# A change to a kernel

A Trainium2 kernel in raw Bass. Each change is traced through the code before it is run; then its result is given, and at the end why.

## The inputs

From the reference program:

~~~python
D_MODEL = 1024
BATCH = 1
SEQ = 1024
DEPTH = 1
HEAD_DIM = 64
N_HEADS_DIL = D_MODEL // (2 * HEAD_DIM)
N_HEADS_NA = D_MODEL // (2 * HEAD_DIM)
WIDTH_DIL = N_HEADS_DIL * HEAD_DIM
WIDTH_NA = N_HEADS_NA * HEAD_DIM
MIX_WIDTH = WIDTH_DIL + WIDTH_NA
DIL_PATTERNS = ((128, 1), (512, 4), (2048, 16))
DIL_BLOCK = 64
GRID_W = 64
NA_WIN_ROWS = 8
NA_WIN_COLS = 16
NA_Q_ROWS = 4
NA_Q_COLS = 16
NA_K_COLS = 32
N_GROUPS = 4
EXPERTS_PER_GROUP = 4
N_EXPERTS = N_GROUPS * EXPERTS_PER_GROUP
TOP_K_EXPERT = 2
D_EXPERT = 256
RMS_EPS = 1e-6
NEG_INF = -1e30
D_MIX = D_MODEL
EPS = 1e-6
GLA_HEADS = 4
GLA_DV_TOTAL = D_MIX // 2
GLA_DK_TOTAL = GLA_DV_TOTAL // 2
GLA_DK = GLA_DK_TOTAL // GLA_HEADS
GLA_DV = GLA_DV_TOTAL // GLA_HEADS
GLA_LOW_RANK = 16
GLA_GATE_NORM = 16.0
GLA_CHUNK = 64
S5_WIDTH = D_MIX // 4
S5_GROUP = 16
S5_GROUPS = S5_WIDTH // S5_GROUP
S5_STATE = 64
S5_DT_MIN = 1e-3
S5_DT_MAX = 1e-1
RG_WIDTH = D_MIX // 4
RG_HEADS = 4
RG_HEAD_DIM = RG_WIDTH // RG_HEADS
def setup_inputs(seed=0):
    out = dict(first_inputs(seed))
    for name, value in second_inputs(seed + 1).items():
        if name != "x":
            out[name + "_2"] = value
    return out
def setup_inputs(seed=0):
    import zlib
    import numpy as np
    out = dict(_drawn_inputs(seed))
    spreads = {}
    factors = {'b_group': 5.342,
     'b_router': 3.451,
     's5_lambda_re_2': 200.0,
     's5_lambda_im_2': 34.92,
     's5_log_dt_2': 30.344,
     's5_c_re_2': 21.416,
     's5_b_re_2': 8.0,
     's5_b_im_2': 8.0,
     's5_c_im_2': 8.0}
    for name, (base, spread) in spreads.items():
        noise = np.random.default_rng([zlib.crc32(name.encode()), seed]).standard_normal(out[name].shape)
        drawn = base * np.exp(spread * noise) if base else spread * noise
        out[name] = __import__('jax').numpy.asarray(drawn.astype(out[name].dtype))
    for name, factor in factors.items():
        out[name] = (out[name] * factor).astype(out[name].dtype)
    return out
~~~

## The kernel

This version passes the check below. Parts that the changes do not touch are left out, as marked.

~~~python
import concourse.bass as bass
from concourse import mybir
from contextlib import ExitStack
import numpy as np
P = 128
S = 1024
D = 1024
NT = D // P
HALF = 512
DH = 64
NH = 16
NEG = -1e30
EPS = 1e-6
SLOTS = 4
RING = 4
STRIP = 1920
NF, NI = 7 * P, 5 * P
N_EXP, N_GRP, EPG = 16, 4, 4
F_EXP = 256
NBLK = 2 * S // P + N_EXP - 1
# ... lines 21 to 26 stand in the diff
_at = 0
for _name, _n in (("norm_mix", 8), ("g_out", 8), ("norm_ffn", 8), ("norm_final", 8), ("attn_norm", 8),
                  ("gk_bias", 2), ("gla_norm", 1), ("lam_re", 8), ("lam_im", 8), ("log_dt", 8), ("s5_d", 2),
                  ("b_glu", 2), ("s5_norm", 2), ("rg_w", 8), ("rg_cb", 2), ("rg_ba", 2), ("rg_bx", 2),
                  ("rg_lam", 2), ("rg_norm", 2), ("mlp_norm", 8), ("ff_w", 3 * FF), ("ff_cb", FF), ("final_norm", 8)):
# ... lines 32 to 43 left out
def build(nc, xT, params, w_in, w_out, w_moe, w_in2, w_out2, w_up, w_down, dil_strip, na_strip, s5_b, s5_c, out):
    f32, i32, u32 = mybir.dt.float32, mybir.dt.int32, mybir.dt.uint32
    ALU, ACT, AX = mybir.AluOpType, mybir.ActivationFunctionType, mybir.AxisListType
    x_slots = nc.dram_tensor("x_slots", (NBLK * P, D), f32, kind="Internal").ap()
    y_slots = nc.dram_tensor("y_slots", (NBLK * P, D), f32, kind="Internal").ap()
    ctx = ExitStack()
    with ctx:
        def sb(name, shape, dt=f32):
# ... lines 52 to 60 stand in the diff
        s5p = sb("s5p", [P, 26, 8])
        sp4 = sb("sp4", [P, 2])
        epsc = sb("epsc", [P, 1])
        negm = sb("negm", [P, 4])
        den = sb("den", [P, 4])
# ... lines 66 to 71 stand in the diff
            return cst[:, MCOLS[name] + c:MCOLS[name] + c + n]
        ones, ident = mat("ones"), mat("ident")
        mix_ones = ones
        w_loaded = [sem(f"w_loaded{i}") for i in range(RING)]
        mm_done = sem("mm_done")
        x_loaded = [sem(f"x_loaded{i}") for i in range(4)]
        cst_loaded = sem("cst_loaded")
        strip_loaded = [sem(f"strip_loaded{i}") for i in range(2)]
        x_again = sem("x_again")
        s5_loaded = sem("s5_loaded")
        zero_set, slots_zeroed, x_scattered = sem("zero_set"), sem("slots_zeroed"), sem("x_scattered")
        expert_dma = [sem(f"expert_dma{i}") for i in range(XBUF)]
        expert_loaded, blocks_done = sem("expert_loaded"), sem("blocks_done")
        block_loaded = [sem(f"block_loaded{i}") for i in range(2)]
        y_stored = [sem(f"y_stored{i}") for i in range(3)]
        y_gathered = [sem(f"y_gathered{i}") for i in range(4)]
        member_ready, rank_read, dispatch_ready, xtm_ready = (
            sem("member_ready"), sem("rank_read"), sem("dispatch_ready"), sem("xtm_ready"))
        xT_ready, up_ready, hT_ready, y_ready, ysum_ready = (
            sem("xT_ready"), sem("up_ready"), sem("hT_ready"), sem("y_ready"), sem("ysum_ready"))
        ysum_added = sem("ysum_added")
# ... lines 93 to 98 stand in the diff
        h_ready = sem("h_ready")
        gdiff_ready, gexp_done, tdiff_ready, texp_done = (
            sem("gdiff_ready"), sem("gexp_done"), sem("tdiff_ready"), sem("texp_done"))
        silu_ready = sem("silu_ready")
        in2_ready = sem("in2_ready")
        qz_ready, onep_ready, s5v_ready, pool_link, s5c_ready = (sem(n) for n in ("qz_ready", "onep_ready", "s5v_ready", "pool_link", "s5c_ready"))
        conv_ready, gates_ready, tanh_ready, root_ready, ggate_ready, rg_ready = (
            sem("conv_ready"), sem("gates_ready"), sem("tanh_ready"), sem("root_ready"), sem("ggate_ready"), sem("rg_ready"))
        s5b_ready, s5bT_ready, s5x_ready, s5y_ready, s5g_ready, s5s_ready, s5_ready = (
            sem("s5b_ready"), sem("s5bT_ready"), sem("s5x_ready"), sem("s5y_ready"), sem("s5g_ready"), sem("s5s_ready"), sem("s5_ready"))
        s5in_ready, gk_biased, gexps_used, decay_ready, gk_abs, gk_exp, gk_ln, bc_ready, gexps, gprods, klT_ready, state_ready, intra_ready, o_ready, gsilu, gla_ready = (
            sem(n) for n in ("s5in_ready", "gk_biased", "gexps_used", "decay_ready", "gk_abs", "gk_exp", "gk_ln", "bc_ready", "gexps", "gprods", "klT_ready", "state_ready",
                             "intra_ready", "o_ready", "gsilu", "gla_ready"))
        conv0_ready, conv1_ready, gelu_ready, ffact_ready = (
            sem("conv0_ready"), sem("conv1_ready"), sem("gelu_ready"), sem("ffact_ready"))
        dve_link, act_link = sem("dve_link"), sem("act_link")
# ... lines 115 to 125 stand in the diff
            return at[0] - k
        norms = []
        sq_base = [0]
# ... lines 129 to 144 stand in the diff
        use_s, use_t, use_o = {}, {}, {}
        for t in range(NU + LAG_O):
            if t < NU:
                use_s[t] = take(1)
            if 0 <= t - LAG_T < NU:
# ... lines 150 to 157 stand in the diff
        P_XTM = take(8)
        P_RANK = take(1)
        use_x, use_g, use_y, use_h = {}, {}, {}, {}
        for t in range(NBLK + 2):
            for lag, of in ((0, use_x), (1, use_g), (2, use_y), (1, use_h)):
                if 0 <= t - lag < NBLK:
                    of[t - lag] = take(1)
        P_YSUM = take(8)
# ... lines 166 to 186 left out
        P_KLT = take(2)
        P_KV = take(8)
        P_SC = take(4)
        P_O = []
        n_gla = []
        for h in range(4):
# ... lines 193 to 201 stand in the diff
        for u in range(NU):
            emptied[use_s[u]], emptied[use_t[u]], emptied[use_o[u]] = (scores_ready, u + 1), (pT_ready, u + 1), (heads_done, u + 1)
        emptied[P_ROUTE], emptied[P_RANK] = (gdiff_ready, 1), (rank_read, 1)
        for b in range(NBLK):
            emptied[use_x[b]], emptied[use_g[b]] = (xT_ready, b + 1), (up_ready, b + 1)
            emptied[use_h[b]], emptied[use_y[b]] = (hT_ready, b + 1), (y_ready, b + 1)
        for m in range(8):
            emptied[P_OUT + m] = (h_ready, m + 1)
# ... lines 210 to 216 stand in the diff
        for m in range(19):
            emptied[MAIN[m]] = (in2_ready, m + 1)
        for m in range(2):
            emptied[P_S5T + m] = (s5bT_ready, m + 1)
            emptied[P_GLU + m] = (s5s_ready, m + 1)
            emptied[P_GK + m] = (gk_biased, m + 1)
            emptied[P_KLT + m] = (klT_ready, m + 1)
        for m in range(4):
            emptied[P_RG[m]] = (gates_ready, m + 1)
# ... lines 226 to 236 stand in the diff
            return W[:, p0:p0 + 2, :]
        EC, ES, TA, TB = [Wp[19], Wp[21]], [Wp[20], Wp[22]], Wp[23], Wp[24]
# ... lines 239 to 245 stand in the diff
              "w2": (368, 8), "t4": (376, 32), "v4b": (408, 32), "c4": (440, 32), "tm": (472, 8), "gs": (480, 8),
              "t5": (488, 32), "nblk": (520, 16), "ends": (536, 16), "start": (552, 16), "fe": (568, NBLK), "fq": (600, NBLK),
              "s1": (640, 128), "s2": (768, 128), "member": (896, 128), "p1": (1024, 8), "p2": (1032, 8),
              "p1i": (1040, 8), "p2i": (1048, 8), "wait_i": (1056, NBLK), "page_i": (1088, NBLK), "ends_i": (1120, 16),
              "tot": (1152, 128), "base": (1280, 144), "cmp": (1424, 16 * NBLK), "ntok": (1936, 16)}
        routing = W[:, 8:10, :].rearrange("p a b -> p (a b)")
# ... lines 252 to 260 left out
        xw = W[:, 13:13 + XBUF * XPG, :].rearrange("p a b -> p (a b)")
        YG = [Wp[13 + i] for i in range(4)]
        @block.sync
        def _(sp):
            def experts():
                for e in range(N_EXP):
                    if e == 0:
                        sp.wait_ge(mm_done, done(use_o[NU - 1]))
                        sp.wait_ge(heads_done, NU)
                    if e == 2:
                        sp.wait_ge(mm_done, done(P_RANK - 1))
                    if e >= XBUF:
                        if e == XBUF:
                            sp.wait_ge(dispatch_ready, 1)
                        sp.wait_ge(blocks_done, sp.value_load(R("ends_i")[0:1, e - XBUF:e - XBUF + 1].bitcast(i32), min_val=1, max_val=NBLK + 1))
                    sp.dma_start(xw[:, (e % XBUF) * XPG * S:(e % XBUF + 1) * XPG * S], w_moe[e]).then_inc(expert_dma[e % XBUF], 16)
                    if e >= 1:
                        sp.wait_ge(expert_dma[(e - 1) % XBUF], 16 * ((e - 1) // XBUF + 1))
                        sp.sem_inc(expert_loaded, 1)
                sp.wait_ge(expert_dma[(N_EXP - 1) % XBUF], 16 * ((N_EXP - 1) // XBUF + 1))
                sp.sem_inc(expert_loaded, 1)
            for i in range(4):
                sp.dma_start(hT[:, 2 * i:2 * i + 2, :], xT[:, 2 * i:2 * i + 2, :]).then_inc(x_loaded[i], 16)
                if i == 0:
                    sp.dma_start(cst[:], params).then_inc(cst_loaded, 16)
            for u, src in enumerate(units):
# ... lines 287 to 298 stand in the diff
            sp.wait_ge(out_stored, 16 * NT)
        STRIPS = [hT[:, 0:2, :].rearrange("p a b -> p (a b)")[:, 0:STRIP],
                  hT[:, 2:4, :].rearrange("p a b -> p (a b)")[:, 0:STRIP]]
        SB = [hT[:, 4, :], hT[:, 5, :], W[:, 24, :]]
        PT = [hT[:, 6, :], hT[:, 7, :]]
# ... lines 304 to 329 stand in the diff
                for name in ("p1i", "p2i"):
                    pool.indirect_dma_start(x_slots, bass.IndirectOffsetOnAxis(ap=R(name)[:, tt:tt + 1].bitcast(u32), axis=0),
                                            Wp[tt], None, bounds_check=NBLK * P - 1, oob_is_err=True).then_inc(x_scattered, 16)
            pool.wait_ge(x_scattered, 16 * 2 * NT)
            for b in range(NBLK):
                if b >= 2:
                    pool.wait_ge(mm_done, done(use_x[b - 2]))
                pool.dma_start(XB[b % 2], x_slots[b * P:(b + 1) * P, :]).then_inc(block_loaded[b % 2], 16)
            for i in range(3):
                pool.wait_ge(y_stored[i], 16 * ((NBLK - i + 2) // 3))
            pool.wait_ge(mm_done, done(use_y[NBLK - 1]))
            for tt in range(NT):
                for r, name in enumerate(("p1i", "p2i")):
# ... lines 343 to 345 left out
                    pool.indirect_dma_start(YG[k], None, y_slots, bass.IndirectOffsetOnAxis(ap=R(name)[:, tt:tt + 1].bitcast(u32), axis=0),
                                            bounds_check=NBLK * P - 1, oob_is_err=True).then_inc(y_gathered[k], 16)
            pool.wait_ge(ysum_ready, NT)
            pool.dma_start(W[:, 10:12, :], s5_b).then_inc(s5_loaded, 16)
            pool.dma_start(Wp[18][:, 0:512], s5_c).then_inc(s5_loaded, 16)
            links = [0]
            def link(ins):
                links[0] += 1
                ins.then_inc(pool_link, 1)
                pool.wait_ge(pool_link, links[0])
            for j in range(8):
# ... lines 357 to 361 left out
                link(pool.tensor_tensor(QB, vr, es, ALU.mult))
                pool.tensor_tensor(vr, vr, ec, ALU.mult)
# ... lines 364 to 369 stand in the diff
                if n >= SLOTS:
                    pe.wait_ge(*emptied[n - SLOTS])
                return PS[n % SLOTS]
            def unit(u):
                pe.wait_ge(w_loaded[u % RING], 16 * (u // RING + 1))
                return ring[:, u % RING, :]
            def column_tile(u, n, rhs, kt=NT):
                ps, w = slot(n), unit(u)
                for half in range(2):
                    for k in range(kt):
                        mm = pe.matmul(ps[:, half * HALF:(half + 1) * HALF], w[:, k * P:(k + 1) * P],
# ... lines 381 to 386 stand in the diff
                    for k in range(NT):
                        mm = pe.matmul(ps[:, tt * P:(tt + 1) * P], lhs[k][:, tt * P:(tt + 1) * P],
                                       w[:, k * P:(k + 1) * P], start=(k == 0), stop=(k == NT - 1))
                mm.then_inc(mm_done, 1)
            def norm(c):
                ps = slot(c["use"])
                for t in range(c["tiles"]):
                    pe.wait_ge(sq_ready, c["sq0"] + t + 1)
                    for half in range(2):
                        mm = pe.matmul(ps[:, half * HALF:(half + 1) * HALF], ones,
                                       c["scratch"][t % 2][:, half * HALF:(half + 1) * HALF],
                                       start=(t == 0), stop=(t == c["tiles"] - 1))
# ... lines 399 to 415 stand in the diff
                                   k[:, c0:c1], start=True, stop=True)
                mm.then_inc(mm_done, 1)
# ... lines 418 to 433 left out
            pe.wait_ge(qkv_ready, 24)
            for t in range(NU + LAG_O):
                if t < NU:
                    scores(t)
                if 0 <= t - LAG_T < NU:
                    turn(t - LAG_T)
                if 0 <= t - LAG_O < NU:
# ... lines 441 to 449 stand in the diff
            for tt in range(NT):
                for k in range(NT):
                    mm = pe.matmul(ps[:, tt * 20:(tt + 1) * 20], Bp[k][:, tt * P:(tt + 1) * P],
# ... lines 453 to 462 left out
            pe.matmul(ps[:, HALF:HALF + P], ones, R("member"), start=True, stop=True).then_inc(mm_done, 1)
# ... lines 464 to 506 left out
            pe.wait_ge(normed, n_att2["index"] + 1)
# ... lines 508 to 607 left out
            for h in range(4):
# ... lines 609 to 612 left out
                for tt in range(NT):
                    o = ps[:, tt * P:(tt + 1) * P]
                    mm = pe.matmul(o, vv[:, tt, h * P:(h + 1) * P], Mp[h][:, tt * P:(tt + 1) * P], start=True, stop=False)
                    for c in range(2):
# ... lines 617 to 619 left out
                        mm = pe.matmul(ps[:, n * CH:(n + 1) * CH], states[m][r0:r0 + DH, n, :],
                                       Wp[PG_Q + m][r0:r0 + DH, n * CH:(n + 1) * CH], start=False, stop=(c == 1))
                mm.then_inc(mm_done, 1)
                norm(n_gla[h])
            pe.wait_ge(gla_ready, 4)
# ... lines 625 to 646 stand in the diff
            links = [0]
            def link(ins):
                links[0] += 1
                ins.then_inc(act_link, 1)
                act.wait_ge(act_link, links[0])
            def norm(c, gate=None):
                for t in range(c["tiles"]):
                    if gate is not None:
                        gate(t)
                    if c["sq0"] + t >= 2:
# ... lines 657 to 671 stand in the diff
                act.wait_ge(mm_done, done(n))
                ps = PS[n % SLOTS]
                if m < 16:
                    dst, src = Wp[m], ps[:, :]
                else:
                    dst = W[:, 16:24, (m - 16) * P:(m - 15) * P]
                    src = ps[:, :].rearrange("p (a b) -> p a b", a=NT)
                act.activation(dst, src, ACT.Copy, scale=DH ** -0.5 if m < 8 else 1.0).then_inc(qkv_ready, 1)
# ... lines 680 to 684 left out
                               accum_out=den[:, u % 4:u % 4 + 1]).then_inc(exp_done, 1)
            def copy_pT(u):
# ... lines 687 to 694 stand in the diff
            for t in range(NU + LAG_T):
                if t < NU:
                    expo(t)
                if t >= LAG_T:
                    copy_pT(t - LAG_T)
            def heads_gate(t):
# ... lines 701 to 706 stand in the diff
            act.wait_ge(gdiff_ready, 1)
            act.activation(R("gd"), R("gd"), ACT.Exp).then_inc(gexp_done, 1)
            act.wait_ge(tdiff_ready, 1)
            act.activation(R("d1"), R("d1"), ACT.Exp).then_inc(texp_done, 1)
            for tt in range(NT):
                act.wait_ge(mm_done, done(P_XTM + tt))
                act.activation(Wp[tt], PS[(P_XTM + tt) % SLOTS][:, :], ACT.Copy).then_inc(xtm_ready, 1)
            act.wait_ge(x_scattered, 16 * 2 * NT)
            def block_xT(b):
# ... lines 716 to 718 left out
                act.activation(XT[b % 2], PS[use_x[b] % SLOTS][:, :], ACT.Copy).then_inc(xT_ready, 1)
            def block_silu(b):
# ... lines 721 to 723 left out
                act.activation(SG[b % 2], PS[use_g[b] % SLOTS][:, 0:F_EXP], ACT.Silu).then_inc(silu_ready, 1)
# ... lines 725 to 734 left out
            def fin1_gate(t):
                act.wait_ge(normed, n_fin1["index"] + 1)
            norm(n_att2, fin1_gate)
            act.wait_ge(normed, n_att2["index"] + 1)
# ... lines 739 to 742 left out
            def take_out(count=1):
                for _ in range(count):
# ... lines 745 to 748 left out
                    if m < 14:
                        dst, src = dsts[m], ps[:, :]
                    elif m < 18:
                        dst, src = vdst[:, :, (m - 14) * P:(m - 13) * P], ps[:, :].rearrange("p (a b) -> p a b", a=NT)
                    else:
                        dst, src = Bp[0][0:16, :], ps[0:16, :]
                    act.activation(dst, src, ACT.Copy, scale=DH ** -0.5 if m in (6, 7) else 1.0).then_inc(in2_ready, 1)
            take_out(6)
            for c in range(2):
                act.wait_ge(mm_done, done(P_S5T + c))
                act.activation(BT[c], PS[(P_S5T + c) % SLOTS][:, :], ACT.Copy).then_inc(s5bT_ready, 1)
# ... lines 760 to 781 left out
            for c in range(2):
                n = P_GLU + c
                act.wait_ge(mm_done, done(n))
                act.activation(Wp[22 - c], PS[n % SLOTS][:, :], ACT.Sigmoid, bias=par("b_glu", c)).then_inc(s5s_ready, 1)
# ... lines 786 to 805 left out
            for m in range(2):
                n = P_KLT + m
                act.wait_ge(mm_done, done(n))
                act.activation(Wp[21 + m], PS[n % SLOTS][:, :], ACT.Copy).then_inc(klT_ready, 1)
            for h in range(4):
                act.activation(Wp[PG_G + h], Wp[PG_G + h], ACT.Silu).then_inc(gsilu, 1)
            for h in range(4):
# ... lines 813 to 816 left out
                act.activation(n_gla[h]["src"][0], PS[n % SLOTS][:, :], ACT.Copy).then_inc(o_ready, 1)
                act.wait_ge(o_ready, h + 1)
                norm(n_gla[h])
# ... lines 820 to 827 stand in the diff
                act.activation(Wp[22 + j % 3], PS[n % SLOTS][:, :], ACT.Identity, bias=par("ff_cb", j),
# ... lines 829 to 836 stand in the diff
            links = [0]
            def link(ins):
                links[0] += 1
                ins.then_inc(dve_link, 1)
                dve.wait_ge(dve_link, links[0])
            def norm(c, last=None):
                r = c["scratch"][2]
                dve.wait_ge(std_ready, c["index"] + 1)
# ... lines 845 to 850 stand in the diff
                        ins.then_inc(last, 1)
                if last is None:
# ... lines 853 to 859 stand in the diff
                return small[:, free.pop(0), :]
            def ts(out, a, s1, s2, op0, op1=ALU.bypass):
                if s2 is None:
# ... lines 863 to 867 left out
            def tt_(out, a, b, op, signal=None):
                ins = dve.tensor_tensor(out, a, b, op)
                if signal is None:
                    link(ins)
                else:
                    ins.then_inc(signal, 1)
# ... lines 874 to 1004 left out
            def head_out(u):
# ... lines 1006 to 1009 left out
                dve.tensor_copy(Bp[h // 2][r0:r0 + DH, i * P:(i + 1) * P], PS[n % SLOTS][0:DH, 0:P]).then_inc(heads_done, 1)
# ... lines 1011 to 1019 left out
            def add_to_h(n0, base):
                for m in range(8):
                    dve.wait_ge(mm_done, done(n0 + m))
                    dve.tensor_tensor(Hp[m], PS[(n0 + m) % SLOTS][:, :], Hp[m], ALU.add).then_inc(h_ready, 1)
# ... lines 1024 to 1036 left out
            dve.tensor_tensor(v3("gd", 4), g4, bc("gm", 4), ALU.subtract).then_inc(gdiff_ready, 1)
# ... lines 1038 to 1053 left out
            dve.tensor_tensor(R("d1"), R("m2"), R("m1"), ALU.subtract).then_inc(tdiff_ready, 1)
# ... lines 1055 to 1072 left out
            base = R("base")
# ... lines 1074 to 1104 left out
            dve.sem_inc(blocks_done, 1)
            dve.wait_ge(x_scattered, 16 * 2 * NT)
            def block_up(b):
# ... lines 1108 to 1110 left out
                dve.tensor_tensor(HA[b % 2], PS[use_g[b] % SLOTS][:, F_EXP:2 * F_EXP], SG[b % 2], ALU.mult).then_inc(up_ready, 1)
            def block_hT(b):
# ... lines 1113 to 1115 left out
                dve.tensor_copy(HAT[b % 2], PS[use_h[b] % SLOTS][:, 0:F_EXP]).then_inc(hT_ready, 1)
            def block_y(b):
                dve.wait_ge(mm_done, done(use_y[b]))
                dve.sem_inc(blocks_done, 1)
                if b >= 3:
                    dve.wait_ge(y_stored[b % 3], 16 * (b // 3))
                dve.tensor_copy(YB[b % 3], PS[use_y[b] % SLOTS][:, :]).then_inc(y_ready, 1)
# ... lines 1123 to 1126 left out
            for tt in range(NT):
# ... lines 1128 to 1135 left out
                cols = hT[:, :, tt * P:(tt + 1) * P]
# ... lines 1137 to 1142 left out
            for j in range(8):
                cols = slice(j * P, (j + 1) * P)
# ... lines 1145 to 1147 left out
            for j in range(8):
                cols = slice(j * P, (j + 1) * P)
# ... lines 1150 to 1156 left out
            for c in range(2):
# ... lines 1158 to 1160 left out
                for s_ in range(1, 4):
                    ins = dve.scalar_tensor_tensor(out=y[:, s_:S], in0=x[:, 0:S - s_], scalar=par("rg_w", 2 * (3 - s_) + c),
# ... lines 1163 to 1165 left out
                    else:
                        ins.then_inc(conv_ready, 1)
# ... lines 1168 to 1187 left out
            def s5_out(j):
                r = slice(32 * (j % 4), 32 * (j % 4) + 32)
                dve.wait_ge(mm_done, done(P_CX[j]))
                dve.tensor_tensor(YS[j // 4][r, :], PS[P_CX[j] % SLOTS][r, :], YS[j // 4][r, :], ALU.add).then_inc(s5y_ready, 1)
            for j in range(8):
# ... lines 1193 to 1219 left out
                dve.tensor_tensor_scan(vi, rr.to_broadcast([P, S]), vi, 0.0, ALU.mult, ALU.add).then_inc(s5v_ready, 1)
# ... lines 1221 to 1250 left out
            dve.tensor_tensor(chunks(ex), b3, mid, ALU.subtract).then_inc(bc_ready, 1)
            dve.wait_ge(gexps, 1)
            link(dve.tensor_tensor(pair(4), q, ex, ALU.mult))
            dve.tensor_tensor(chunks(ex), mid, b3, ALU.subtract).then_inc(gexps_used, 1)
            dve.wait_ge(gexps, 2)
            link(dve.tensor_tensor(pair(19), k, ex, ALU.mult))
            dve.tensor_tensor(chunks(ex), end, b3, ALU.subtract).then_inc(gexps_used, 1)
# ... lines 1258 to 1287 left out
            for h in range(4):
# ... lines 1289 to 1293 left out
                for tt_ in range(NT):
                    cols = slice(tt_ * P, (tt_ + 1) * P)
                    last = dve.copy_predicated(Mp[h][:, cols], causal, PS[n % SLOTS][:, cols])
                last.then_inc(intra_ready, 1)
            for h in range(4):
                norm_c = n_gla[h]
                norm(norm_c)
                dve.wait_ge(gsilu, h + 1)
# ... lines 1302 to 1320 stand in the diff
    ad = np.abs(d)
    count = ((ad <= 64).astype(int) + ((d % 4 == 0) & (ad <= 256)) + (d % 16 == 0))
    base = np.where(count > 0, np.log(np.maximum(count, 1)), NEG)
    slopes = 2.0 ** -np.arange(1, 9)
    return np.stack([np.where(count > 0, base - s * ad, NEG) for s in slopes]).astype(np.float32)
# ... lines 1326 to 1336 left out
    return np.ascontiguousarray(np.concatenate([full, inner], axis=2))
# ... lines 1338 to 1340 left out
def pack(i):
    f = np.float32
    def tiles(v):
# ... lines 1344 to 1346 left out
    def put(name, a, cols=PCOLS):
        a = np.asarray(a, f)
        cst[:a.shape[0], cols[name]:cols[name] + a.shape[1]] = a
    put("norm_mix", tiles(i["norm_mix_g"][0]))
    put("g_out", np.concatenate([tiles(i["g_out_dil"][0]), tiles(i["g_out_na"][0])], 1))
    put("norm_ffn", tiles(i["norm_ffn_g"][0]))
# ... lines 1353 to 1368 left out
    put("mlp_norm", tiles(i["mlp_norm_2"][0]))
# ... lines 1370 to 1393 left out
    cols = {"dil": [w[:, 512 * n:512 * (n + 1)] for n in range(3)], "na": [w[:, 1536 + 512 * n:1536 + 512 * (n + 1)] for n in range(3)]}
    w_in = column_units(np.concatenate([cols["dil"][0], cols["na"][0], cols["dil"][1], cols["na"][1], cols["dil"][2], cols["na"][2]], 1))
    gate, up = (np.asarray(i[n][0]).reshape(N_EXP, NT, P, F_EXP) for n in ("w_gate", "w_up"))
    gu = np.concatenate([gate, up], 3).transpose(0, 2, 1, 3).reshape(N_EXP, P, 4 * S)
    dn = np.asarray(i["w_down"][0]).reshape(N_EXP, 2, P, D).transpose(0, 2, 1, 3).reshape(N_EXP, P, 2 * S)
    moe = np.concatenate([gu, dn], 2)
    w_in2 = column_units(np.concatenate([w2[:, 1808:2064], w2[:, 2064:2320], w2[:, 1552:1808], w2[:, 0:512], w2[:, 1024:1536], w2[:, 512:1024]], 1))
# ... lines 1401 to 1407 stand in the diff
        for n, part in enumerate(("re", "im")):
            bm[r:r + 64, n, j, c0:c0 + 16] = i[f"s5_b_{part}_2"][0][g]
            cm[r:r + 64, n, j, (g % 2) * 16:(g % 2) * 16 + 16] = i[f"s5_c_{part}_2"][0][g].T
    return {
        "xT": np.ascontiguousarray(x.T.reshape(NT, P, S).transpose(1, 0, 2)),
# ... lines 1413 to 1428 left out
~~~

## The check

Each version is built for the chip and then run in the instruction-level simulator with its race detector on. The run must end, and the outputs must be finite and agree with the reference within bounds. A version can fail by a data race, a semaphore race, a deadlock, NaN or inf, wrong values, a read of memory that it has not written, or a refusal by the build. The simulator fills memory that was never written with NaN and refuses most reads of bytes that still belong to an earlier tile.

## Change 1, to the kernel above

~~~diff
--- before.py
+++ after.py
@@ -21,6 +21,12 @@
 XPG = 6
 XBUF = 3
 FF = 22
+FF_GROUPS = [range(0, 6), range(6, 12), range(12, 18), range(18, FF)]
+FF_KEEP = 7
+FFN_STEPS = [("up", j) for j in FF_GROUPS[0]]
+for _g in range(4):
+    _next = list(FF_GROUPS[_g + 1]) if _g < 3 else []
+    FFN_STEPS += [("up", j) for j in _next[:1]] + [("down", _g)] + [("up", j) for j in _next[1:]]
 CH = 64
 NCH = S // CH
 PCOLS = {}
@@ -52,9 +58,13 @@
             return ctx.enter_context(nc.sbuf_tensor(name, shape, dt))
         def sem(name):
             return ctx.enter_context(nc.semaphore(name))
+        f32r = mybir.dt.float32r
+        with ExitStack() as second:
+            hTr = [second.enter_context(nc.sbuf_tensor(f"hT_part{t}", [P, S], f32r)) for t in range(NT)]
+            Wr = [second.enter_context(nc.sbuf_tensor(f"work_part{t}", [P, S], f32r)) for t in range(37)]
         hT = sb("hT", [P, NT, S])
+        W = sb("work", [P, 37, S])
         ring = sb("ring", [P, RING, NT * P])
-        W = sb("work", [P, 37, S])
         bT = W[:, 29:37, :]
         cst = sb("cst", [P, NCOL])
         small = sb("small", [P, 40, 8])
@@ -66,6 +76,9 @@
         rden = sb("rden", [P, 4])
         decay = sb("decay", [P, 2, NCH])
         PS = [ctx.enter_context(nc.psum_tensor(f"ps{i}", [P, S], f32)) for i in range(SLOTS)]
+        BHI = [Wr[29 + t][:, :] for t in range(NT)]
+        WHI, WLO = [Wr[25][:, :], Wr[27][:, :]], [Wr[26][:, :], Wr[28][:, :]]
+        WHI_F = [a.bitcast(f32) for a in WHI]
         def par(name, c=0, n=1):
             return cst[:, PCOLS[name] + c:PCOLS[name] + c + n]
         def mat(name, c=0, n=P):
@@ -93,6 +106,9 @@
         out_stored = sem("out_stored")
         sq_ready, sq_used, std_ready, normed = sem("sq_ready"), sem("sq_used"), sem("std_ready"), sem("normed")
         eps_set = sem("eps_set")
+        whi_ready, wlo_ready = sem("whi_ready"), sem("wlo_ready")
+        xn_ready, xhi_ready, xlo_ready = sem("xn_ready"), sem("xhi_ready"), sem("xlo_ready")
+        prod_ready, ffhi_ready = sem("prod_ready"), sem("ffhi_ready")
         qkv_ready = sem("qkv_ready")
         scores_ready, exp_done, probs_ready, pT_ready, heads_done = (
             sem("scores_ready"), sem("exp_done"), sem("probs_ready"), sem("pT_ready"), sem("heads_done"))
@@ -115,11 +131,16 @@
         final_ready = sem("final_ready")
         units = [w_in[n] for n in range(24)] + [w_out[n] for n in range(8)]
         units += [w_in2[n] for n in range(18)] + [w_out2[n] for n in range(8)]
-        units += [w_up[n] for n in range(2 * FF)] + [w_down[n] for n in range(24)]
+        for what, i in FFN_STEPS:
+            if what == "up":
+                units += [w_up[2 * i], w_up[2 * i + 1]]
+            else:
+                units += [w_down[8 * i + m, :, 0:len(FF_GROUPS[i]) * P] for m in range(8)]
         U_IN, U_OUT, U_IN2 = 0, 24, 32
         U_OUT2 = U_IN2 + 18
         U_UP = U_OUT2 + 8
-        U_DOWN = U_UP + 2 * FF
+        split_units = list(range(0, U_IN2)) + list(range(U_UP, len(units)))
+        split_of = {u: n for n, u in enumerate(split_units)}
         at = [0]
         def take(k):
             at[0] += k
@@ -129,16 +150,20 @@
         emptied = {}
         def done(n):
             return n + 1 - sum(c["use"] < n for c in norms)
-        def add_norm(src, gain, dst, scratch, tiles, use):
+        split_base = [0]
+        def add_norm(src, gain, dst, scratch, tiles, use, parts=None, shared_root=True):
             norms.append(dict(src=src, gain=gain, dst=dst, scratch=scratch, tiles=tiles, use=use, sq0=sq_base[0],
-                              index=len(norms)))
+                              index=len(norms), parts=parts, xn0=split_base[0], shared_root=shared_root))
+            if parts:
+                split_base[0] += tiles
             sq_base[0] += tiles
             emptied[use] = (std_ready, len(norms))
             return norms[-1]
         Hp = [hT[:, t, :] for t in range(NT)]
         Bp = [bT[:, t, :] for t in range(NT)]
         Wp = [W[:, t, :] for t in range(29)]
-        n_mix = add_norm(Hp, "norm_mix", Bp, Wp[22:25], 8, take(1))
+        n_mix = add_norm(Hp, "norm_mix", [Wp[20], Wp[21]] * 4, Wp[22:25], 8, take(1),
+                         parts=(BHI, [hTr[t][:, :] for t in range(NT)]))
         U_QKV = take(24)
         LAG_T, LAG_O = 2, 3
         NU = NH * NT
@@ -150,8 +175,10 @@
                 use_t[t - LAG_T] = take(1)
             if 0 <= t - LAG_O < NU:
                 use_o[t - LAG_O] = take(1)
-        n_dil = add_norm(Bp[0:4], "g_out", Bp[0:4], Wp[16:19], 4, take(1))
-        n_na = add_norm(Bp[4:8], "g_out", Bp[4:8], Wp[19:22], 4, take(1))
+        YHI, YLO = [Wr[t][:, :] for t in range(8)], [Wr[8 + t][:, :] for t in range(8)]
+        n_dil = add_norm(Bp[0:4], "g_out", Bp[0:4], Wp[16:19], 4, take(1), parts=(YHI[0:4], YLO[0:4]))
+        n_na = add_norm(Bp[4:8], "g_out", Bp[4:8], Wp[19:22], 4, take(1), parts=(YHI[4:8], YLO[4:8]),
+                        shared_root=False)
         P_OUT = take(8)
         n_ffn = add_norm(Hp, "norm_ffn", Bp, Wp[10:13], 8, take(1))
         P_ROUTE = take(1)
@@ -193,9 +220,18 @@
             P_O.append(take(1))
             n_gla.append(add_norm([Wp[4 + h] if h < 2 else Wp[17 + h]], "gla_norm", [Bp[h]], [Wp[8 + 13 * (h % 2)], None, Wp[9]], 1, take(1)))
         P_OUT2 = take(8)
-        n_mlp = add_norm(Hp, "mlp_norm", Bp, Wp[22:25], 8, take(1))
-        P_UP = take(2 * FF)
-        P_DOWN = take(8)
+        XLO = [Wr[t][:, :] for t in range(8)]
+        n_mlp = add_norm(Hp, "mlp_norm", [Wp[20], Wp[21]] * 4, Wp[22:25], 8, take(1), parts=(BHI, XLO))
+        P_UP, P_DOWN = {}, {}
+        for what, i in FFN_STEPS:
+            if what == "up":
+                P_UP[i] = take(2)
+            else:
+                P_DOWN[i] = take(8)
+        group_of = {j: g for g, group in enumerate(FF_GROUPS) for j in group}
+        FHI = [Wr[8 + i][:, :] for i in range(FF_KEEP)]
+        FHI_F = [a.bitcast(f32) for a in FHI]
+        FLO = [Wr[8 + FF_KEEP + i][:, :] for i in range(FF_KEEP)]
         n_fin2 = add_norm(Hp, "final_norm", Hp, Wp[22:25], 8, take(1))
         for m in range(24):
             emptied[U_QKV + m] = (qkv_ready, m + 1)
@@ -210,7 +246,8 @@
             emptied[P_XTM + m] = (xtm_ready, m + 1)
             emptied[P_YSUM + m] = (ysum_ready, m + 1)
             emptied[P_OUT2 + m] = (h_ready, 8 + m + 1)
-            emptied[P_DOWN + m] = (h_ready, 16 + m + 1)
+            for g in range(4):
+                emptied[P_DOWN[g] + m] = (h_ready, 16 + 8 * g + m + 1)
             emptied[P_KV + m] = (state_ready, m + 1)
             emptied[P_BU[m]] = emptied[P_BU[m] + 1] = (s5in_ready, m + 1)
             emptied[P_CX[m]] = (s5y_ready, m + 1)
@@ -226,11 +263,13 @@
             emptied[P_SC + m] = (intra_ready, m + 1)
             emptied[P_O[m]] = (o_ready, m + 1)
         for j in range(FF):
-            emptied[P_UP + 2 * j] = (conv1_ready, j + 1)
-            emptied[P_UP + 2 * j + 1] = (ffact_ready, j + 1)
+            emptied[P_UP[j]] = (conv1_ready, j + 1)
+            emptied[P_UP[j] + 1] = (prod_ready, j + 1)
         unit_use = [U_QKV + m for m in range(24)] + [P_OUT + m for m in range(8)]
         unit_use += MAIN[0:18]
-        unit_use += [P_OUT2 + m for m in range(8)] + [P_UP + j for j in range(2 * FF)] + [P_DOWN + j // 3 for j in range(24)]
+        unit_use += [P_OUT2 + m for m in range(8)]
+        for what, i in FFN_STEPS:
+            unit_use += [P_UP[i], P_UP[i] + 1] if what == "up" else [P_DOWN[i] + m for m in range(8)]
         Mp = Wp[25:29]
         PG_U, PG_RX, PG_RG, PG_Q, PG_K, PG_V, PG_G = 0, 2, 4, 6, 8, 10, 14
         def pair(p0):
@@ -239,7 +278,6 @@
         VR, VI, QA, QB = [Wp[25], Wp[10]], [Wp[26], Wp[11]], Wp[12], Wp[13]
         BT, YS = [Wp[27], Wp[28]], [Wp[4], Wp[5]]
         cmat = Wp[18][:, 0:512].rearrange("p (c j n) -> p c j n", c=2, j=8)
-        QZ = [Wp[25], Wp[26]]
         block = ctx.enter_context(nc.Block())
         RV = {"L": (0, 160), "gd": (160, 32), "oh": (192, 32), "gm": (224, 8), "gw": (232, 8), "v4": (240, 32),
               "o1": (272, 32), "o2": (304, 32), "m1": (336, 8), "m2": (344, 8), "d1": (352, 8), "w1": (360, 8),
@@ -287,12 +325,14 @@
                 if u == U_OUT:
                     sp.wait_ge(zero_set, 1)
                     for b in range(NBLK):
-                        sp.dma_start(x_slots[b * P:(b + 1) * P, :], hT[:, 7, :]).then_inc(slots_zeroed, 16)
+                        sp.dma_start(x_slots[b * P:(b + 1) * P, :], Wp[28]).then_inc(slots_zeroed, 16)
                 if u == U_IN2 + RING:
                     experts()
-                if u >= RING:
+                if u >= RING and u - RING in split_of:
+                    sp.wait_ge(wlo_ready, split_of[u - RING] + 1)
+                elif u >= RING:
                     sp.wait_ge(mm_done, done(unit_use[u - RING]))
-                sp.dma_start(ring[:, u % RING, :], src).then_inc(w_loaded[u % RING], 16)
+                sp.dma_start(ring[:, u % RING, 0:src.shape[-1]], src).then_inc(w_loaded[u % RING], 16)
             for t in range(NT):
                 sp.wait_ge(final_ready, t + 1)
                 sp.dma_start(out[:, t, :], hT[:, t, :]).then_inc(out_stored, 16)
@@ -304,26 +344,34 @@
         @block.gpsimd
         def _(pool):
             pool.memset(epsc[:], EPS).then_inc(eps_set, 1)
-            pool.wait_ge(normed, n_mix["index"] + 1)
-            pool.memset(QZ[0][DH:P, :], 0.0)
-            pool.memset(QZ[1][0:DH, :], 0.0)
+            def split(n):
+                u = split_units[n]
+                cols = units[u].shape[-1]
+                pool.wait_ge(w_loaded[u % RING], 16 * (u // RING + 1))
+                if n >= 2:
+                    pool.wait_ge(mm_done, done(unit_use[split_units[n - 2]]))
+                w = ring[:, u % RING, 0:cols]
+                pool.tensor_copy(WHI[n % 2][:, 0:cols], w).then_inc(whi_ready, 1)
+                pool.wait_ge(whi_ready, n + 1)
+                pool.tensor_tensor(WLO[n % 2][:, 0:cols], w, WHI_F[n % 2][:, 0:cols], ALU.subtract).then_inc(wlo_ready, 1)
+            for n in range(24):
+                split(n)
+            pool.wait_ge(mm_done, done(U_QKV + 23))
+            pool.memset(Wp[28], 0.0).then_inc(zero_set, 1)
             for h in range(NH):
-                r = slice((h % 2) * DH, (h % 2 + 1) * DH)
-                if h == 0:
-                    pool.wait_ge(qkv_ready, 8)
-                else:
-                    if h >= 2:
-                        pool.wait_ge(mm_done, done(use_s[NT * (h - 1) - 1]))
-                pool.tensor_copy(QZ[h % 2][r, :], Wp[h // 2][r, :]).then_inc(qz_ready, 1)
                 if h >= 2:
                     pool.wait_ge(scores_ready, NT * (h - 1))
                 if h < 8:
                     pool.dma_start(STRIPS[h % 2], dil_strip[h]).then_inc(strip_loaded[h % 2], 16)
                 else:
                     pool.dma_start(STRIPS[h % 2][:, 0:NF + NI], na_strip[h - 8]).then_inc(strip_loaded[h % 2], 16)
+            pool.wait_ge(slots_zeroed, 16 * NBLK)
+            split(24)
+            split(25)
             pool.wait_ge(heads_done, NU)
             pool.dma_start(hT[:], xT).then_inc(x_again, 16)
-            pool.wait_ge(slots_zeroed, 16 * NBLK)
+            for n in range(26, 32):
+                split(n)
             pool.wait_ge(dispatch_ready, 1)
             for tt in range(NT):
                 pool.wait_ge(xtm_ready, tt + 1)
@@ -364,6 +412,9 @@
                 link(pool.tensor_tensor(vi, vi, ec, ALU.mult))
                 pool.tensor_tensor(vr, vr, QA, ALU.subtract)
                 pool.tensor_tensor(vi, vi, QB, ALU.add).then_inc(s5x_ready, 1)
+            pool.wait_ge(mm_done, done(P_O[3]))
+            for n in range(32, len(split_units)):
+                split(n)
         @block.tensor
         def _(pe):
             def slot(n):
@@ -381,6 +432,32 @@
                                        rhs[k][:, half * HALF:(half + 1) * HALF], start=(k == 0), stop=(k == kt - 1))
                         if half == 1 and k == kt - 1:
                             mm.then_inc(mm_done, 1)
+            def parts_tile(u, n, hi, lo, ready=None, base=0):
+                ps, s = slot(n), split_of[u]
+                pe.wait_ge(wlo_ready, s + 1)
+                whi, wlo = WHI[s % 2], WLO[s % 2]
+                for half in range(2):
+                    c = slice(half * HALF, (half + 1) * HALF)
+                    for k in range(len(hi)):
+                        if ready is not None and half == 0:
+                            pe.wait_ge(ready, base + k + 1)
+                        w = slice(k * P, (k + 1) * P)
+                        pe.matmul(ps[:, c], whi[:, w], hi[k][:, c], start=(k == 0), stop=False)
+                        pe.matmul(ps[:, c], whi[:, w], lo[k][:, c], start=False, stop=False)
+                        mm = pe.matmul(ps[:, c], wlo[:, w], hi[k][:, c], start=False, stop=(k == len(hi) - 1))
+                mm.then_inc(mm_done, 1)
+            def parts_token_tile(u, n, hi, lo):
+                ps, s = slot(n), split_of[u]
+                pe.wait_ge(wlo_ready, s + 1)
+                whi, wlo = WHI[s % 2], WLO[s % 2]
+                for tt in range(NT):
+                    c = slice(tt * P, (tt + 1) * P)
+                    for k in range(NT):
+                        w = slice(k * P, (k + 1) * P)
+                        pe.matmul(ps[:, c], hi[k][:, c], whi[:, w], start=(k == 0), stop=False)
+                        pe.matmul(ps[:, c], hi[k][:, c], wlo[:, w], start=False, stop=False)
+                        mm = pe.matmul(ps[:, c], lo[k][:, c], whi[:, w], start=False, stop=(k == NT - 1))
+                mm.then_inc(mm_done, 1)
             def token_tile(u, n, lhs):
                 ps, w = slot(n), unit(u)
                 for tt in range(NT):
@@ -399,17 +476,16 @@
                     mm.then_inc(sq_used, 1)
             pe.wait_ge(cst_loaded, 16)
             norm(n_mix)
-            pe.wait_ge(normed, n_mix["index"] + 1)
             for m in range(16):
-                column_tile(U_IN + m, U_QKV + m, Bp)
+                parts_tile(U_IN + m, U_QKV + m, *n_mix["parts"], xlo_ready if m == 0 else None, n_mix["xn0"])
             for m in range(16, 24):
-                token_tile(U_IN + m, U_QKV + m, Bp)
+                parts_token_tile(U_IN + m, U_QKV + m, *n_mix["parts"])
             def scores(u):
                 h, i = u // NT, u % NT
                 k0, k1 = key_tiles(h, i)
                 ps = slot(use_s[u])
-                q, k = QZ[h % 2], Wp[8 + h // 2]
-                pe.wait_ge(qz_ready, h + 1)
+                r = slice((h % 2) * DH, (h % 2 + 1) * DH)
+                q, k = Wp[h // 2][r, :], Wp[8 + h // 2][r, :]
                 for c0 in range(k0 * P, k1 * P, HALF):
                     c1 = min(c0 + HALF, k1 * P)
                     mm = pe.matmul(ps[:, c0 - k0 * P:c1 - k0 * P], q[:, i * P:(i + 1) * P],
@@ -441,9 +517,8 @@
                     mix(t - LAG_O)
             norm(n_dil)
             norm(n_na)
-            pe.wait_ge(normed, n_na["index"] + 1)
             for m in range(8):
-                column_tile(U_OUT + m, P_OUT + m, Bp)
+                parts_tile(U_OUT + m, P_OUT + m, YHI, YLO, xlo_ready if m == 0 else None, n_dil["xn0"])
             norm(n_ffn)
             pe.wait_ge(normed, n_ffn["index"] + 1)
             ps = slot(P_ROUTE)
@@ -625,22 +700,18 @@
             for m in range(8):
                 column_tile(U_OUT2 + m, P_OUT2 + m, Bp)
             norm(n_mlp)
-            pe.wait_ge(normed, n_mlp["index"] + 1)
-            for j in range(2 * FF):
-                column_tile(U_UP + j, P_UP + j, Bp)
-            pe.wait_ge(ffact_ready, FF)
-            for m in range(8):
-                ps = slot(P_DOWN + m)
-                for half in range(2):
-                    for c in range(3):
-                        if half == 0:
-                            unit(U_DOWN + 3 * m + c)
-                        w = ring[:, (U_DOWN + 3 * m + c) % RING, :]
-                        for k in range(8 if c < 2 else 6):
-                            kk = 8 * c + k
-                            mm = pe.matmul(ps[:, half * HALF:(half + 1) * HALF], w[:, k * P:(k + 1) * P],
-                                           Wp[kk][:, half * HALF:(half + 1) * HALF], start=(kk == 0), stop=(kk == FF - 1))
-                mm.then_inc(mm_done, 1)
+            u = U_UP
+            for what, i in FFN_STEPS:
+                if what == "up":
+                    for n in range(2):
+                        parts_tile(u + n, P_UP[i] + n, BHI, XLO, xlo_ready if u + n == U_UP else None, n_mlp["xn0"])
+                    u += 2
+                else:
+                    group = FF_GROUPS[i]
+                    hi, lo = [FHI[j % FF_KEEP] for j in group], [FLO[j % FF_KEEP] for j in group]
+                    for m in range(8):
+                        parts_tile(u + m, P_DOWN[i] + m, hi, lo, ffact_ready if m == 0 else None, group[0])
+                    u += 8
             norm(n_fin2)
         @block.scalar
         def _(act):
@@ -657,15 +728,20 @@
                         act.wait_ge(sq_used, c["sq0"] + t - 1)
                     act.activation(c["scratch"][t % 2], c["src"][t], ACT.Square).then_inc(sq_ready, 1)
                 act.wait_ge(sq_used, c["sq0"] + c["tiles"])
-                if c["index"]:
+                if c["index"] and c["shared_root"]:
                     act.wait_ge(normed, c["index"])
                 act.activation(c["scratch"][2], PS[c["use"] % SLOTS][:, :], ACT.Sqrt, bias=epsc[:],
                                scale=1.0 / (P * c["tiles"])).then_inc(std_ready, 1)
+            def norm_parts(c):
+                for t in range(c["tiles"]):
+                    act.wait_ge(xn_ready, c["xn0"] + t + 1)
+                    act.activation(c["parts"][0][t], c["dst"][t], ACT.Copy).then_inc(xhi_ready, 1)
             act.wait_ge(eps_set, 1)
             def x_gate(t):
                 if t % 2 == 0:
                     act.wait_ge(x_loaded[t // 2], 16)
             norm(n_mix, x_gate)
+            norm_parts(n_mix)
             act.wait_ge(normed, 1)
             for m in range(24):
                 n = U_QKV + m
@@ -687,8 +763,6 @@
                 k0, k1 = key_tiles(u // NT, u % NT)
                 n = use_t[u]
                 act.wait_ge(mm_done, done(n))
-                if u == 1:
-                    act.wait_ge(slots_zeroed, 16 * NBLK)
                 if u >= 2:
                     act.wait_ge(mm_done, done(use_o[u - 2]))
                 act.activation(PT[u % 2][:, 0:(k1 - k0) * P], PS[n % SLOTS][:, 0:(k1 - k0) * P], ACT.Copy).then_inc(pT_ready, 1)
@@ -701,6 +775,8 @@
                 act.wait_ge(heads_done, NU)
             norm(n_dil, heads_gate)
             norm(n_na, heads_gate)
+            norm_parts(n_dil)
+            norm_parts(n_na)
             def h_gate(t):
                 act.wait_ge(h_ready, t + 1)
             norm(n_ffn, h_gate)
@@ -820,8 +896,9 @@
             def out2_gate(t):
                 act.wait_ge(h_ready, 8 + t + 1)
             norm(n_mlp, out2_gate)
+            norm_parts(n_mlp)
             for j in range(FF):
-                n = P_UP + 2 * j
+                n = P_UP[j]
                 act.wait_ge(mm_done, done(n))
                 if j >= 3:
                     act.wait_ge(ffact_ready, j - 2)
@@ -829,8 +906,12 @@
                                scale=par("ff_w", 2 * FF + j)).then_inc(conv0_ready, 1)
                 act.wait_ge(conv1_ready, j + 1)
                 act.activation(Wp[22 + j % 3], Wp[22 + j % 3], ACT.Gelu_apprx_tanh).then_inc(gelu_ready, 1)
+                act.wait_ge(prod_ready, j + 1)
+                if j >= FF_KEEP:
+                    act.wait_ge(mm_done, done(P_DOWN[group_of[j - FF_KEEP]] + 7))
+                act.activation(FHI[j % FF_KEEP], Wp[22 + j % 3], ACT.Copy).then_inc(ffhi_ready, 1)
             def down_gate(t):
-                act.wait_ge(h_ready, 16 + t + 1)
+                act.wait_ge(h_ready, 16 + 8 * 3 + t + 1)
             norm(n_fin2, down_gate)
         @block.vector
         def _(dve):
@@ -845,6 +926,20 @@
                 link(dve.reciprocal(r, r))
                 for t in range(c["tiles"]):
                     g = par(c["gain"], t + (4 if c is n_na else 0))
+                    if c["parts"]:
+                        n = c["xn0"] + t
+                        dve.scalar_tensor_tensor(out=c["dst"][t], in0=c["src"][t], scalar=g, in1=r,
+                                                 op0=ALU.mult, op1=ALU.mult).then_inc(xn_ready, 1)
+                        dve.wait_ge(xn_ready, n + 1)
+                        dve.wait_ge(xhi_ready, n + 1)
+                        ins = dve.tensor_tensor(c["parts"][1][t], c["dst"][t], c["parts"][0][t].bitcast(f32), ALU.subtract)
+                        if t < c["tiles"] - 1:
+                            ins.then_inc(xlo_ready, 1)
+                            continue
+                        ins.then_inc(xlo_ready, 1)
+                        dve.wait_ge(xlo_ready, n + 1)
+                        dve.sem_inc(normed, 1)
+                        return
                     ins = dve.scalar_tensor_tensor(out=c["dst"][t], in0=c["src"][t], scalar=g, in1=r,
                                                    op0=ALU.mult, op1=ALU.mult)
                     if last is not None:
@@ -853,7 +948,6 @@
                     ins.then_inc(normed, 1)
                     dve.wait_ge(normed, c["index"] + 1)
             norm(n_mix)
-            dve.memset(hT[:, 7, :], 0.0).then_inc(zero_set, 1)
             dve.wait_ge(cst_loaded, 16)
             free = list(range(40))
             def tmp():
@@ -1302,19 +1396,23 @@
                 dve.tensor_tensor(Bp[h], Bp[h], Wp[PG_G + h], ALU.mult).then_inc(gla_ready, 1)
             add_to_h(P_OUT2, 8)
             norm(n_mlp)
-            for j in range(FF):
-                n = P_UP + 2 * j
+            for what, i in FFN_STEPS:
+                if what == "down":
+                    add_to_h(P_DOWN[i], 16 + 8 * i)
+                    continue
+                j, n = i, P_UP[i]
                 y, x = Wp[22 + j % 3], PS[n % SLOTS]
                 dve.wait_ge(conv0_ready, j + 1)
                 link(dve.scalar_tensor_tensor(out=y[:, 1:S], in0=x[:, 0:S - 1], scalar=par("ff_w", FF + j), in1=y[:, 1:S],
                                               op0=ALU.mult, op1=ALU.add))
                 dve.scalar_tensor_tensor(out=y[:, 2:S], in0=x[:, 0:S - 2], scalar=par("ff_w", j), in1=y[:, 2:S],
                                          op0=ALU.mult, op1=ALU.add).then_inc(conv1_ready, 1)
-                dve.wait_ge(conv1_ready, j + 1)
                 dve.wait_ge(gelu_ready, j + 1)
                 dve.wait_ge(mm_done, done(n + 1))
-                dve.tensor_tensor(Wp[j], PS[(n + 1) % SLOTS][:, :], y, ALU.mult).then_inc(ffact_ready, 1)
-            add_to_h(P_DOWN, 16)
+                dve.tensor_tensor(y, PS[(n + 1) % SLOTS][:, :], y, ALU.mult).then_inc(prod_ready, 1)
+                dve.wait_ge(prod_ready, j + 1)
+                dve.wait_ge(ffhi_ready, j + 1)
+                dve.tensor_tensor(FLO[j % FF_KEEP], y, FHI_F[j % FF_KEEP], ALU.subtract).then_inc(ffact_ready, 1)
             norm(n_fin2, final_ready)
 def dilated_strips():
     d = np.arange(STRIP)[None, :] - 896 - np.arange(P)[:, None]
@@ -1401,7 +1499,7 @@
     up_u = column_units(i["w_up_2"][0])
     w_up = np.stack([up_u[j // 2 + (j % 2) * FF] for j in range(2 * FF)])
     down = column_units(np.concatenate([i["w_down_2"][0], np.zeros((2 * P, D), f)], 0))
-    w_down = np.ascontiguousarray(down.reshape(8, P, 3, NT * P).transpose(0, 2, 1, 3).reshape(24, P, NT * P))
+    w_down = np.ascontiguousarray(down.reshape(8, P, 4, 6 * P).transpose(2, 0, 1, 3).reshape(32, P, 6 * P))
     bm, cm = np.zeros((P, 2, 8, P), f), np.zeros((P, 2, 8, 32), f)
     for g in range(16):
         r, j, c0 = (g % 2) * 64, g // 2, (g % 8) * 16
~~~

### Trace

1. The hunks in order.
 - Constants: FFN groups and steps.
 - Allocation: `hT_part*` and `work_part*` (f32r) are opened and closed, then `hT` and `W` are allocated, with `ring` after them.
 - Names: WHI = pages 25, 27; WLO = 26, 28; BHI = 29..36. New semaphores whi, wlo, xn, xhi, xlo, prod, ffhi.
 - Units and `split_of`; `add_norm` gains parts; n_mix goes to BHI/hTr; n_dil and n_na go to YHI (pages 0..7) and YLO (8..15).
 - P_UP and P_DOWN become dicts; FHI pages 8..14, FLO 15..21; emptied and unit_use follow; QZ is gone.
 - Sync: the zero source is now Wp[28], and the ring wait becomes `wlo_ready` for split units.
 - Pool: `split`. PE: `parts_tile`, `parts_token_tile`. ACT: `norm_parts`, FHI copies. DVE: the parts branch and product. Host: w_down as 32 units of 768 columns.

2. Addresses. Eight hT parts plus 37 work parts of 4096 bytes fill 45 × 4096 = 184320 bytes, as do `hT` (32768) and `W` (151552) together. With `W` placed straight after `hT`, part t lies on page t. Both real buffers keep their sizes, so the total does not grow.

3. n_mix, trip t=0. DVE writes Wp[20] and raises xn_ready to 1; ACT copies it to BHI[0], xhi_ready 1; DVE waits for both and writes hTr[0] over Hp[0]. The squares that read Hp[0] ended before std_ready. At t=2 DVE rewrites Wp[20] after xhi_ready 2, hence after ACT read trip 0. At t=7 `dve.wait_ge(xlo_ready, n + 1)` precedes the `normed` increment. ACT writes V into pages 16..23 only after `act.wait_ge(normed, 1)`, so pages 20 and 21 are free by then.

4. Do the strips or SB/PT overwrite hTr while QKV reads it? Pool runs `pool.wait_ge(mm_done, done(U_QKV + 23))` before the first strip DMA. SB and PT are written after score matmuls, later in PE order, and the Trainium skill (TensorE page) states that matmuls complete in program order. Covered.

5. Split, first trips. n=0: w_loaded[0] ≥ 16, copy to page 25, wait whi_ready 1, subtract into 26. n=2 waits for the matmuls of unit 0 before page 25 is rewritten. Sync at u=4 waits wlo_ready 1, so ring slot 0 has been read by Pool. PE reads only WHI and WLO. A mid trip, n=24: page 28 was the zero source, and split(25) writes it; `pool.wait_ge(slots_zeroed, 16 * NBLK)` stands before both splits.

6. Is there a cycle around U_OUT? Sync at u=24 waits zero_set, which needs QKV done, which needs units up to 23. Those are loaded. Pool then issues strips paced by scores_ready, which need no later weights. Units 24..27 load after wlo_ready 21..24; u=28 needs split(24), after slots_zeroed. No cycle here.

7. n_dil and n_na. ACT runs norm(n_dil), norm(n_na), then both `norm_parts`. With `shared_root=False` n_na does not wait on `normed`, so ACT reaches norm_parts(n_dil), which DVE needs. Scratch roots are pages 18 and 21, separate. YHI replaces queries and YLO replaces keys in pages 0..15; heads_gate waited heads_done NU, so all scores are over.

8. PE scores now take Wp rows 0..63 or 64..127 for both q and k, the same start partition on both operands. Legal, and the data are ACT-written under qkv_ready 24.

9. The replaced sync wait near the experts. `experts()` runs at u == U_IN2+RING = 36, ahead of that unit's own wait. Its first gates are `sp.wait_ge(mm_done, done(use_o[NU - 1]))` and `sp.wait_ge(heads_done, NU)`. The first DMA writes xw columns 0..6·S, that is pages 13..18. What did u=35 wait for? Formerly mm_done for unit 31, which is P_OUT+7, so all output-projection matmuls were over. Now unit 31 is in `split_of` with n=31, and u=35 waits `wlo_ready` ≥ 32.

10. What does wlo_ready 32 imply? Pool's split(31) waited w_loaded for unit 31 and mm_done for `unit_use[split_units[29]]` = P_OUT+5. P_OUT+6 may be unfinished. P_OUT+7 itself begins with `pe.wait_ge(wlo_ready, s + 1)`, s=31, hence value 32: the same value that frees sync. So neither P_OUT+6 nor P_OUT+7 is ordered before sync's next steps.

11. What do those matmuls read? `parts_tile(U_OUT + m, P_OUT + m, YHI, YLO, ...)`, with YLO[t] = Wr[8+t], pages 8..15. YLO[5], [6], [7] are pages 13, 14, 15. For m=7, k=5, `whi[:, w], lo[k][:, c]` reads page 13 in both halves. The expert 0 DMA writes page 13 at the same time. Does another gate stand between? After u=35's ring DMA, sync enters `experts()` with e=0; the two waits were met before the projection began. `if e == 2` waits P_RANK-1, but only for the third expert. The loop body and `experts` are printed whole, so no unseen line supplies the order.

12. Could the old code have had the overlap harmlessly? The old projection read Bp, pages 29..36, and the old u=35 wait held experts until P_OUT+7. The change both moved operands onto pages 13..15 and removed the wait. Expert 1 (pages 19..24) meets n_na scratch 19..21, whose use ended before P_OUT+0 finished; n_ffn scratch is 10..12, outside.

13. The FFN. FF_KEEP=7: j=7 writes FHI[0] after P_DOWN of group 0, m=7. FLO[0] is written after ffhi_ready 8, so it inherits that. Products use pages 22..24, reused at j+3 after ffact_ready j+1. PE order up(6), down(0), up(7..) matches DVE's step order. XLO pages 0..7 and BHI stay untouched. `add_to_h` totals 16+32 matches down_gate's 16+24+t+1. The host reshape (8, P, 4, 768) to 32 units fits 4 groups, the last sliced to 512.

14. Ranking. The unordered pair is the expert 0 DMA write of pages 13..15 against P_OUT+6 and P_OUT+7 matmul reads. It occurs before any FFN step and follows from missing order, not from a rare schedule. A cycle or illegal operand was not found before it. The forecast is a data race in SBUF.

Verdict before the run: it fails with a data race (chance of passing: 5 in 100).

### Result

The version failed with a data race.

~~~text
RaceCondition: Single-core race (core 0)
WRITE(work) without proper synchronization with prior op READ(work_part10) which is PE instruction #4216, but this WRITE is only synchronized with PE instructions through #4208.
Prior Instruction I-6335 :  PE Matmult out=[dt.float32@ps0_set:[[1024, 128], [1, 512]]] in=[dt.float32r@work_part10_set:[[1024, 128], [1, 512]], dt.float32r@work_part27_set+256:[[1024, 128], [1, 128]]] start_tensor_calc=False stop_tensor_calc=False tile_size=(128, 128) tile_position=(0, 0) 
Current Instruction I-15972 : ACT Activation wait:S[sq_used]>=15 out=[dt.float32@work_set+10240:[[37888, 128], [1, 1024]]] in=[dt.float32@hT_set:[[8192, 128], [1, 1024]], 0, 1, 0] func=ActivationFunctionType.Square  update:S[sq_ready]++1
~~~

## Trying a fix

ACT's Square writes `work` at element 10240, page 10: the first scratch page of `n_ffn`. It waits `sq_used` 15 and, through `h_gate`, only `h_ready` 1, so PE is known through #4208. PE #4216 reads page 10 as YLO[2]. The eighth matmul after #4208 fits `P_OUT + 1`: six for k=0 and 1, then hi, then `lo[2]`, with page 27 at +256. Step 12 wrongly called pages 10..12 outside; the change put YLO on 8..15, while the old projection read Bp. The expert 0 write that steps 9 to 11 found is the same slip on pages 13..15. Both writers need completion of `P_OUT + 7`. Moving the scratch would meet pages 13..24, claimed by experts 0 and 1, so waits are the smaller cure.

~~~diff
--- before.py
+++ after.py
@@ -304,5 +304,5 @@
                 for e in range(N_EXP):
                     if e == 0:
-                        sp.wait_ge(mm_done, done(use_o[NU - 1]))
+                        sp.wait_ge(mm_done, done(P_OUT + 7))
                         sp.wait_ge(heads_done, NU)
                     if e == 2:
@@ -780,4 +780,5 @@
             def h_gate(t):
                 act.wait_ge(h_ready, t + 1)
+            act.wait_ge(mm_done, done(P_OUT + 7))
             norm(n_ffn, h_gate)
             act.wait_ge(gdiff_ready, 1)
~~~

Every projection matmul precedes both writes, since PE finishes them in order. No cycle appears: units 24..31 are loaded before `experts()`, and DVE's `add_to_h` frees the PSUM slots without the `n_ffn` squares. The larger count also implies the old `use_o` wait. No space is added. The remaining risk is a later fault that this early stop hid, in the FFN splits or in left-out users of pages 25..28; the printed FFN counts agree, so passing is likelier than not. Chance of passing: 77 in 100.

The patched version passed the check.

The pass shows that the detector found no race with the two waits in place; neither hunk ran alone, and the patched version was not run on a chip. The squares of `n_ffn` now wait for the whole projection, which scratch on pages 10 and 11 requires. The try's "Moving the scratch would meet pages 13..24" is not shown for every page: `Bp`, on pages 29..36, was not weighed. Step 12 was not "wrongly called": its "outside" is true of expert 1's pages. That `add_to_h` frees the slots there is likely, since the call is left out.

## Why change 1 failed

The deciding rule comes from the code: `h_ready` 1 vouches for one output tile, while each of the eight tiles reads every `YLO` page, so no wait orders the write after the reads of the other seven tiles. Before the change, separate pages protected the scratch. The Trainium skill (architecture page) says that engines run independently and unsynchronised concurrent access is a real hazard, so a chip can produce wrong projections; not run.

The trace in hindsight. The class was right, but the reported pair was missed. Steps 9 to 11 decided it with a different race, expert 0's DMA over `YLO[5]` to `YLO[7]`. The code supports it, but no run shows it; the patched version closes it with `done(P_OUT + 7)`.

Step 14 is false in "The unordered pair is the expert 0 DMA write of pages 13..15": the Square on page 10 against P_OUT+1 is another, and the one reported. Step 12 noted "n_ffn scratch is 10..12, outside", true of expert 1's pages 19..24, but did not test it against `YLO`, pages 8..15.

To carry over. When a change moves matmul operands onto other pages, compare those pages with every later write to them, such as the scratch of the next norm or a DMA target, and find the wait that orders each such write after the last read. A per-tile gate such as `h_ready` 1 covers one output tile, while the remaining tiles may still read every operand page.
